# A change to a kernel

A Trainium2 kernel in raw Bass. Each change is traced through the code before it is run; then its result is given, and at the end why.

## The inputs

From the reference program:

~~~python
D_MODEL = 1024
BATCH = 1
SEQ = 256
DEPTH = 1
GRID_W = 64
CTX_LEN = 256
FNET_DIM = 512
FNET_GROUPS = 4
FNET_GROUP_DIM = FNET_DIM // FNET_GROUPS
HG_DIM = 512
HG_HEADS = 4
HG_HEAD_DIM = HG_DIM // HG_HEADS
HG_CHUNK = 16
D_FF = 2816
CONV_K = 3
N_MOD = 6
EPS = 1e-6
OFF_FNET = 0
OFF_Q = OFF_FNET + FNET_DIM
OFF_FF = OFF_Q + HG_DIM
OFF_FB = OFF_FF + HG_DIM
OFF_I = OFF_FB + HG_DIM
OFF_G = OFF_I + HG_DIM
OFF_GA = OFF_G + HG_DIM
OFF_GB = OFF_GA + D_MODEL
IN_DIM = OFF_GB + D_MODEL
N_MEM = 256
MIX_WIDTH = D_MODEL
POOL_WIDTH = MIX_WIDTH // 2
POOL_GROUPS = 4
POOL_GROUP_DIM = POOL_WIDTH // POOL_GROUPS
POOL_WINDOWS = (2, 4, 8, 16)
GLA_VALUE_WIDTH = MIX_WIDTH - POOL_WIDTH
GLA_KEY_WIDTH = GLA_VALUE_WIDTH // 2
GLA_HEADS = 4
GLA_DK = GLA_KEY_WIDTH // GLA_HEADS
GLA_DV = GLA_VALUE_WIDTH // GLA_HEADS
GLA_GATE_RANK = 16
GLA_GATE_NORMALIZER = 16.0
GLA_CHUNK = 64
OFF_Q_2 = POOL_WIDTH
OFF_K = OFF_Q_2 + GLA_KEY_WIDTH
OFF_V = OFF_K + GLA_KEY_WIDTH
def setup_inputs(seed=0):
    out = dict(first_inputs(seed))
    for name, value in second_inputs(seed + 1).items():
        if name != "x":
            out[name + "_2"] = value
    return out
def setup_inputs(seed=0):
    import zlib
    import numpy as np
    out = dict(_drawn_inputs(seed))
    spreads = {}
    factors = {'ctx': 3.802,
     'c_ctx': 3.253,
     'hg_lb': 8.0,
     'hg_onorm_g': 3.762,
     'ffn_conv_b': 7.614,
     'gk_b_2': 3.334,
     'gla_norm_w_2': 2.92,
     'norm_xattn_w_2': 8.0,
     'norm_mem_w_2': 6.968,
     'ffn_conv_b_2': 45.449,
     'norm_ffn_w_2': 8.0}
    for name, (base, spread) in spreads.items():
        noise = np.random.default_rng([zlib.crc32(name.encode()), seed]).standard_normal(out[name].shape)
        drawn = base * np.exp(spread * noise) if base else spread * noise
        out[name] = jnp.asarray(drawn.astype(out[name].dtype))
    for name, factor in factors.items():
        out[name] = (out[name] * factor).astype(out[name].dtype)
    return out
~~~

## The kernel

This version passes the check below. Parts that the changes do not touch are left out, as marked.

~~~python
import numpy as np
import concourse.bass as bass
from concourse import mybir
from contextlib import ExitStack
F32 = mybir.dt.float32
F32R = mybir.dt.float32r
U8 = mybir.dt.uint8
ALU = mybir.AluOpType
ACT = mybir.ActivationFunctionType
AX = mybir.AxisListType.X
KT = 8
L = 256
NFF = 22
RAW = 4
# ... lines 15 to 21 stand in the diff
VOFF = {}
_at = 0
for _n, _w in VEC:
    VOFF[_n] = _at
# ... lines 26 to 33 left out
class Queues:
    def __init__(self):
        self.ops = {e: [] for e in ("sync", "pe", "act", "dve", "pool")}
        self.count = {}
        self.marks = []
    def op(self, engine, fn, *after, signal=True):
        waits = {}
        def add(t):
            if t is None:
                return
            if isinstance(t, list):
                for x in t:
                    add(x)
            else:
                waits[t[0]] = max(waits.get(t[0], 0), t[1])
# ... lines 49 to 54 left out
        self.ops[engine].append((waits, fn, (engine, 1) if signal else None))
        return token
    def mark(self, name):
        self.marks.append((name, len(self.ops["pe"])))
    def dma(self, engine, sem, out, src, *after):
        self.count[sem] = self.count.get(sem, 0) + 16
        self.op(engine, lambda e: e.dma_start(out, src), *after, signal=False)
        waits, fn, _ = self.ops[engine][-1]
        self.ops[engine][-1] = (waits, fn, (sem, 16))
        return (sem, self.count[sem])
    def run(self, engine, eng, sems):
        seen = {}
        for waits, fn, inc in self.ops[engine]:
            for s, v in sorted(waits.items()):
                if seen.get(s, 0) < v:
                    eng.wait_ge(sems[s], v)
# ... lines 71 to 76 left out
        self.bufs, self.n, self.last = bufs, 0, [[] for _ in bufs]
    def take(self):
        i = self.n % len(self.bufs)
        self.n += 1
        last = self.last[i]
        assert last is not None, "a buffer is taken before it is given back"
        self.last[i] = None
        return i, self.bufs[i], last
    def give(self, i, *tokens):
        self.last[i] = list(tokens)
# ... lines 87 to 93 left out
    def load_more(self, upto=None):
        while self.plan is not None and self.loaded < (len(self.plan) if upto is None else upto):
            j = self.loaded
            if j >= RAW and j - RAW not in self.raw_free:
                return
            name, n, k0, k1, _ = self.plan[j]
            self.tok_load[j] = self.q.dma(
                "sync", f"w{j % RAW}", self.raw[:, j % RAW, 0:(k1 - k0) * 128],
                self.dram[name][n, :, k0 * 128:k1 * 128], self.raw_free.get(j - RAW))
            self.loaded += 1
# ... lines 104 to 127 left out
    def use(self, name, n, k0=0, k1=None, where="pool"):
        k1 = WEIGHTS[name][0] if k1 is None else k1
        i = len(self.used)
        self.used.append((name, n, k0, k1, where))
        if self.plan is None:
            z = self.hi[:, 0, :].rearrange("p (k n) -> p k n", k=8)
            return i, z, z, [], []
        assert self.plan[i] == self.used[i]
        self.load_more()
        self.split_more()
        s = self.hl_index[i] % HL
        hi = self.hi[:, s, :].rearrange("p (k n) -> p k n", k=8)
        lo = self.lo[:, s, :].rearrange("p (k n) -> p k n", k=8)
        return i, hi, lo, [self.tok_split[i][0]], [self.tok_split[i][1]]
# ... lines 142 to 145 left out
def emit(q, W, D, M, banks):
    op = q.op
    lin_ring = Ring(banks[0:4])
    aux_ring = Ring(banks[4:8])
    sq_ring = Ring([M["sq"][:, i, :] for i in range(2)])
    ht_ring = Ring([M["ht"][:, i, :] for i in range(2)])
    rs_ring = Ring([M["rstd"][:, :]])
    vec, ident, ones, cst = M["vec"], M["ident"], M["ones"], M["cst"]
    xT = M["xT"]
    def col(name, i=0, n=1):
        return vec[:, VOFF[name] + i:VOFF[name] + i + n]
    def pe(fn, *after, signal=False):
        return op("pe", fn, *after, signal=signal)
    def mm(out, lhsT, rhs, start, stop, *after, signal=False, share=False):
        return op("pe", lambda e: e.matmul(out, lhsT, rhs, start=start, stop=stop, skip_group_check=share),
                  *after, signal=signal)
    def act(out, in_, func, *after, **kw):
        return op("act", lambda e: e.activation(out, in_, func, **kw), *after)
    def tt(out, a, b, alu, *after, eng="dve"):
        return op(eng, lambda e: e.tensor_tensor(out, a, b, alu), *after)
    def ts(out, a, s1, s2, o1, o2, *after, eng="dve"):
        if o2 is None:
            return op(eng, lambda e: e.tensor_scalar(out, a, s1, None, o1), *after)
        return op(eng, lambda e: e.tensor_scalar(out, a, s1, s2, o1, o2), *after)
    def stt(out, a, s, b, o1, o2, *after):
        return op("dve", lambda e: e.scalar_tensor_tensor(out=out, in0=a, scalar=s, in1=b, op0=o1, op1=o2),
                  *after)
    def copy(out, a, *after, eng="dve"):
        return op(eng, lambda e: e.tensor_copy(out, a), *after)
    def memset(ap, v, *after, eng="dve"):
        return op(eng, lambda e: e.memset(ap, v), *after)
    def halves(hi, lo, src, *after, eng="dve", src2=None):
        a = act(hi, src, ACT.Copy, *after)
        b = tt(lo, src if src2 is None else src2, hi.bitcast(F32), ALU.subtract, a, *after, eng=eng)
        return [a, b]
    def lin(name, n, ps, xh, xl, x_tok, bank_free, k0=0, k1=None, first=True, last=True, where="pool"):
        k1 = WEIGHTS[name][0] if k1 is None else k1
        i, wh, wl, t_hi, t_lo = W.use(name, n, k0, k1, where)
        for k in range(k0, k1):
            a, z = first and k == k0, last and k == k1 - 1
            mm(ps, wh[:, k - k0, :], xh(k), a, False, t_hi, x_tok(k)[:1], bank_free if a else None)
            mm(ps, wl[:, k - k0, :], xh(k), False, False, t_lo)
# ... lines 188 to 196 stand in the diff
                ps = banks_[m // 2][:, (m % 2) * 256:(m % 2) * 256 + 256]
                for k4 in range(4):
                    k = 4 * half + k4
                    first, last = k == 0, k == KT - 1
                    mm(ps, xh(k, m), wh[:, k4, :], first and m % 2 == 0, False, t_hi, x_tok(k),
                       frees[m // 2] if first else None, share=True)
                    mm(ps, xh(k, m), wl[:, k4, :], False, False, t_lo, share=True)
                    t = mm(ps, xl(k, m), wh[:, k4, :], False, last, signal=m == count - 1 and k4 == 3, share=True)
            W.done(i, t)
        return t
    class Stats:
        def __init__(self, count, n):
            self.b, self.ps, self.free = aux_ring.take()
            self.count, self.n, self.i = count, n, 0
        def add(self, src, *after):
            s, sq, free = sq_ring.take()
            t = act(sq[:, 0:self.n], src, ACT.Square, free, *after)
            self.i += 1
            last = self.i == self.count
            m = mm(self.ps[:, 0:self.n], ones[:, :], sq[:, 0:self.n], self.i == 1, last, t, t_ones,
                   self.free if self.i == 1 else None, signal=True)
            sq_ring.give(s, m)
            self.t = m
            return t
        def add2(self, src, src2, after, after2):
            s, sq, free = sq_ring.take()
            act(sq[:, 0:L], src, ACT.Square, free, after)
            t = act(sq[:, L:2 * L], src2, ACT.Square, after2)
            self.i += 1
# ... lines 226 to 233 stand in the diff
            r, rs, free = rs_ring.take()
            t = act(rs[:, 0:self.n], self.ps[:, 0:self.n], ACT.Sqrt, self.t, t_cst, free,
                    scale=scale, bias=cst[:, eps_col:eps_col + 1])
            aux_ring.give(self.b, t)
            t = op("dve", lambda e: e.reciprocal(rs[:, 0:self.n], rs[:, 0:self.n]), t)
            return r, rs[:, 0:self.n], t
    def rcol_at(rs, t_rs, out):
        b, ps, free = aux_ring.take()
        for m in range(2):
            t = pe(lambda e, m=m: e.transpose(ps[:, m * 128:m * 128 + 128], rs[:, m * 128:m * 128 + 128], ident[:, :]),
                   t_rs, t_id, free, signal=True)
        t_misc["rcol"] = copy(out, ps[:, 0:256:128], t)
        aux_ring.give(b, t_misc["rcol"])
    t_misc = {}
    t_cb = []
    mod, amul = M["mod"], M["amul"]
    cb, cbx, junk, ada_buf = M["cb"], M["cbx"], M["junk"], M["ada_buf"]
    slot_free = {}
    def ada_load(engine, j, slot):
        t_misc["load", j] = (slot, q.dma(engine, f"a{slot}", ada_buf[:, slot, :], D["adaT"][j, :, :],
                                         slot_free.get(slot)))
    def ada_sum(j, who, out, c_rows, *after):
        slot, t = t_misc["load", j]
        t = op("dve", lambda e: e.tensor_tensor_reduce(out, ada_buf[:, slot, :], c_rows, 1.0, 0.0, ALU.mult,
# ... lines 258 to 285 stand in the diff
        if j >= end:
            return
        ada_at[0] += 1
        slot = t_misc["load", j][0]
        t = ada_sum(j, 0, ada_buf[:, slot, :], cb[:, :])
        if j + 2 < end:
            ada_load("sync", j + 2, slot)
        t_misc["ada"] = t
        if j % 8 == 7:
            t_misc["mod", j // 8] = tt(mod[:, j - 7:j + 1, 0], mod[:, j - 7:j + 1, 0], col("ada_b", j - 7, 8),
# ... lines 296 to 314 stand in the diff
    t_cst = memset(cst[:, 1:2], 1.0)
    def lb(h):
# ... lines 317 to 386 stand in the diff
    a0, a1 = col("hg_lb", 0, 4), col("hg_lb", 4, 4)
    t = tt(lbs[:, 0:4], a0, a1, ALU.max, t_vec)
    t0 = tt(lbs[:, 4:8], a0, lbs[:, 0:4], ALU.subtract, t)
    t1 = tt(lbs[:, 8:12], a1, lbs[:, 0:4], ALU.subtract, t)
    t = act(lbs[:, 4:12], lbs[:, 4:12], ACT.Exp, t0, t1)
    t2 = tt(lbs[:, 0:4], lbs[:, 4:8], lbs[:, 8:12], ALU.add, t, t1)
    t2 = op("dve", lambda e: e.reciprocal(lbs[:, 0:4], lbs[:, 0:4]), t2)
    t2 = tt(lbs[:, 12:16], lbs[:, 4:8], lbs[:, 0:4], ALU.mult, t2)
# ... lines 395 to 401 stand in the diff
        return hcl[:, k, 0:L]
    def ht_(k):
        return hc_tok[k]
    q.mark("w_in")
    f, kk, V = M["f"], M["kk"], M["V"]
    t_f = {}
    for j in range(8):
        d, h = j // 4, j % 4
        b, ps, free = lin_ring.take()
        t = lin("w_in", IN_FF + j, ps[:, :], lambda k: hch[:, k, :], lambda k: hcl[:, k, :], ht_, free)
        s, sg, fs = sq_ring.take()
# ... lines 413 to 419 stand in the diff
        ada_step()
    t_k = t_f[1, 3]
    for n in range(2):
        (ba, pa, fa), (bb, pb, fb) = lin_ring.take(), lin_ring.take()
        t = lin_tok("w_in_t", 2 + n, [pa, pb], lambda k, m: hch[:, k, m * 128:m * 128 + 128],
                    lambda k, m: hcl[:, k, m * 128:m * 128 + 128], ht_, [fa, fb])
        for i, (b, ps) in enumerate(((ba, pa), (bb, pb))):
            t_V = act(V[:, 2 * i:2 * i + 2, n * 256:n * 256 + 256], ps[:, :].rearrange("p (m n) -> p m n", m=2),
                      ACT.Copy, t)
            lin_ring.give(b, t_V)
# ... lines 430 to 436 stand in the diff
        op("dve", lambda e, h=h: e.tensor_tensor_scan(
            suf[:, 0, h, 254::-1], f[:, 1, 0, h, 255:0:-1], one255, 1.0, ALU.mult, ALU.mult), t_f[0, h], t_one)
        t_suf = op("dve", lambda e, h=h: e.tensor_tensor_scan(
            suf[:, 1, h, 1:256], f[:, 1, 1, h, 0:255], one255, 1.0, ALU.mult, ALU.mult), t_f[1, h], t_one)
    t_kc = [tt(kk[:, 1, d, :, :], kk[:, 1, d, :, :], suf[:, d, :, :], ALU.mult, t_suf, t_k) for d in range(2)]
    q.mark("q")
    qx, Q2 = M["qx"], M["Q2"]
    for h in range(4):
        b, ps, free = lin_ring.take()
# ... lines 446 to 455 left out
    q.mark("ctxS")
    t_kcT = []
    for d in range(2):
        for s_ in range(2):
            b, ps, free = aux_ring.take()
            for h in range(4):
# ... lines 462 to 468 stand in the diff
    for d in range(2):
        b, ps, free = aux_ring.take()
        for h in range(4):
            for s_ in range(2):
                t = mm(ps[:, h * 128:h * 128 + 128], kcT[:, d, s_, h, :], V[:, 2 + s_, h * 128:h * 128 + 128],
                       s_ == 0, s_ == 1, t_kcT, t_V, free, signal=True)
# ... lines 475 to 477 left out
    gab, Gs, FN, t_gab = M["gab"], M["Gs"], M["FN"], {}
    def fill_gate(j):
        b, ps, free = lin_ring.take()
        t = lin("w_in", IN_GA + j, ps[:, 0:L], hx, hxl, ht_, free)
        t_gab[j] = act(gab[:, j, :], ps[:, 0:L], ACT.Sigmoid, t, t_S0_pe, t_misc["diag"])
        lin_ring.give(b, t_gab[j])
# ... lines 484 to 497 stand in the diff
            + [lambda j=j: fill_gate(j) for j in range(16)])
    def fillers(n):
        for _ in range(n):
            if fill:
                fill.pop(0)()
    A, Tt, mask = M["A"], M["T"], M["mask"]
# ... lines 504 to 518 left out
        b, ps, free = aux_ring.take()
# ... lines 520 to 534 left out
    t_upd, t_tot = [t_Q, t_ks], t_k
    for level in range(7):
        s = 1 << level
        for st_ in range(2):
            b, ps, free = aux_ring.take()
            for h in range(4):
# ... lines 541 to 544 left out
                t_sc = mm(block_cols(out, s, 0), kx[:, 1, h, tile], block_cols(Q2[:, 0, h, tile], s, 0),
                          True, True, signal=h == 3)
# ... lines 547 to 555 left out
        for buf, odd, tx, to in ((Q2[:, 1], 1, T[0], 0), (Q2[:, 0], 0, T[1], 1),
                                 (kx[:, 0], 0, T[0], 1), (kx[:, 1], 1, T[1], 0)):
# ... lines 558 to 562 left out
        t_upd, t_tot = u, tn
    T = tots(7)
    t_A2 = []
    for st_ in range(2):
        b, ps, free = aux_ring.take()
# ... lines 568 to 571 left out
        t_A2.append(copy(A[:, st_, :, (1 - st_) * 128:(1 - st_) * 128 + 128],
                         ps[:, :].rearrange("p (h n) -> p h n", h=4), t, t_kc))
        aux_ring.give(b, t_A2[-1])
    t_Qf = [tt(Q2[:, 1, :, 128:256], Q2[:, 1, :, 128:256], T[0][:, :, 0:1].broadcast_to((128, 4, 128)),
               ALU.mult, t, t_tot, t_upd),
            tt(Q2[:, 0, :, 0:128], Q2[:, 0, :, 0:128], T[1][:, :, 1:2].broadcast_to((128, 4, 128)),
# ... lines 578 to 589 stand in the diff
                t = stt(ht[:, 0:L], ps[:, j * L:j * L + L], gain(h), rs[:, j * L:j * L + L],
                        ALU.mult, ALU.mult, t_rs, free)
                t2 = tt(ht[:, 0:L], ht[:, 0:L], gate(h), ALU.mult, t, gate_tok(h))
# ... lines 593 to 599 stand in the diff
        b, ps, free = aux_ring.take()
        for j in range(2):
            h = 2 * n + j
            o = ps[:, j * L:j * L + L]
            hs = slice(h * 128, h * 128 + 128)
            mm(o, V[:, 0, hs], A[:, 0, h, :], True, False, t_A2, t_pick, free)
            mm(o, V[:, 1, hs], A[:, 1, h, :], False, False)
            mm(o, S0[:, 0, h, :], Q2[:, 1, h, :], False, False, t_Qf, t_S0)
# ... lines 608 to 613 stand in the diff
    dft, PP, fmh, fml = M["dft"], M["PP"], M["fmh"], M["fml"]
    fm_tok = []
    for g in range(4):
        b, ps, free = lin_ring.take()
        for m in range(2):
            t = mm(ps[:, :], FN[:, m, g * 128:g * 128 + 128], dft[:, m * 512:m * 512 + 512], m == 0, m == 1,
                   t_misc["fn", g], t_dft, free, signal=m == 1)
        t = act(PP[:, g, :], ps[:, :], ACT.Copy, t, t_hc_free)
        lin_ring.give(b, t)
        b, ps, free = lin_ring.take()
        mm(ps[:, 0:L], dft[:, 1024:1152], PP[:, g, 0:L], True, False, t, free)
        t = mm(ps[:, 0:L], dft[:, 1152:1280], PP[:, g, L:2 * L], False, True, signal=True)
# ... lines 626 to 631 stand in the diff
    over = [t_o, t_Qf, t_pick, t_A2]
    t_cb[:] = [act(cb[:, :], cb[:, :], ACT.Silu,
                   q.dma("sync", "l_cb2", cb[:, :], D["c_row"].broadcast_to((128, 1024)), over))]
    for slot in (4, 5):
        slot_free[slot] = over
        ada_load("sync", 36 + slot, slot)
    for j in range(8):
        ada_step(48)
        b, ps, free = lin_ring.take()
# ... lines 641 to 648 stand in the diff
        h, ht, free = ht_ring.take()
        t = tt(ht[:, 0:L], ps[:, 0:L], gab[:, 8 + j, :], ALU.mult, t, free, t_gab[8 + j])
        lin_ring.give(b, t)
# ... lines 652 to 658 stand in the diff
            b, ps, free = lin_ring.take()
            for n, (k0, k1) in enumerate(chunks):
                t = lin(name, j, ps[:, 0:L], xh, xl, x_tok, free, k0, k1, n == 0, n == len(chunks) - 1)
            if gate is None:
                t = tt(xT[:, j, :], ps[:, 0:L], xT[:, j, :], ALU.add, t, x_tok_old)
            else:
# ... lines 665 to 681 stand in the diff
        ri, rs, t_rs = st.rsqrt(1.0 / 1024, 0)
        out = []
        for k in range(KT):
            h, ht, free = ht_ring.take()
            t = stt(ht[:, 0:L], xT[:, k, :], gain(k), rs, ALU.mult, ALU.mult, t_rs, toks[k], free, extra)
            if shift is not None:
                t = ts(ht[:, 0:L], ht[:, 0:L], shift(k), None, ALU.add, None, t)
            out.append(halves(dst_hi[:, k, :], dst_lo[:, k, :], ht[:, 0:L], t, dst_free))
            ht_ring.give(h, *out[-1])
        rs_ring.give(ri, t)
        return out, t
    t_pe_now = ("pe", q.count["pe"])
# ... lines 694 to 699 stand in the diff
        g_tok = []
        chain, shut = {}, []
# ... lines 702 to 715 left out
        for i in range(NFF):
            ins = []
            for half in range(2):
# ... lines 719 to 724 left out
                t = act(acc, ps[:, 0:L], ACT.Identity, t, a_free, free0, scale=conv.weight(n, conv.centre),
                        bias=conv.bias(n))
# ... lines 727 to 733 left out
            for tap in conv.others:
                for half, (n, p, z, t, a, acc) in enumerate(ins):
                    dst, src = conv.shifted(acc, z, tap)
# ... lines 737 to 773 left out
    st, x_toks = ffn("up", "down", h2h, h2l, h2_tok, conv, pads, accs, sgs, M["gh"], M["gl"],
                     [t_pe_now, x_toks], lambda j: mod[:, 40 + j, 0:1], t_misc["mod", 5], t_xread)
    q.mark("x2norm")
    ri, rs, t_rs = st.rsqrt(1.0 / 1024, 0)
    st = Stats(KT, L)
    toks = []
# ... lines 780 to 795 left out
    B = M
# ... lines 797 to 806 left out
    gl_, zb, az, lg, cs2 = B["glow"], B["zb"], B["az"], B["lg"], B["cs2"]
    b, ps, free = lin_ring.take()
# ... lines 809 to 811 left out
    b, ps, free = lin_ring.take()
# ... lines 813 to 834 left out
        b, ps, free = lin_ring.take()
# ... lines 836 to 839 left out
        b, ps, free = lin_ring.take()
# ... lines 841 to 850 left out
    pp, V2, rg = B["pp"], B["V2"], B["rg"]
    for g in range(4):
        b, ps, free = lin_ring.take()
# ... lines 854 to 867 left out
        b, ps, free = lin_ring.take()
# ... lines 869 to 878 left out
    def pairs(key, ksl, query, qsl, *after):
        out = []
        for p in range(2):
            b, ps, free = aux_ring.take()
            for i in range(2):
                r = slice(64 * p, 64 * p + 64)
                t = mm(ps[:, i * 128:i * 128 + 128], key[r, i, ksl], query[r, i, qsl], True, True, after, free,
                       signal=i == 1)
# ... lines 887 to 900 left out
    for p, (b, ps, t) in enumerate(pairs(k128, slice(0, 128), q128, slice(0, 128), t_128)):
# ... lines 902 to 904 left out
        b, ps, free = lin_ring.take()
# ... lines 906 to 910 left out
    o_banks = []
    for n in range(2):
        b, ps, free = aux_ring.take()
        for j in range(2):
            h = 2 * n + j
            o = ps[:, j * L:j * L + L]
            hs = slice(h * 128, h * 128 + 128)
# ... lines 918 to 923 stand in the diff
        b, ps, free = lin_ring.take()
        t = mm(ps[:, 0:L], B["poolw"][:, g * 128:g * 128 + 128], pl[:, g, :], True, True, t_pl, t_pw, free,
               signal=True)
        h, ht, free = ht_ring.take()
        t = ts(ht[:, 0:L], ps[:, 0:L], col("pool_scale_2", g), None, ALU.mult, None, t, free)
# ... lines 929 to 936 stand in the diff
    q.mark("xattn")
    t_pe_now = ("pe", q.count["pe"])
    hm_tok, t_xread = norm_halves(st, lambda k: col("norm_xattn_w_2", k), x_toks, hmh, hml, t_pe_now)
    qT, E, PT, oh, ol, sm = B["qT"], B["E"], B["PT"], B["oh"], B["ol"], B["sm"]
# ... lines 941 to 945 left out
    def scores(h):
        b, ps, free = aux_ring.take()
        for s_ in range(2):
# ... lines 949 to 955 left out
        ei, ee, free = e_ring.take()
        for s_ in range(2):
            t_ex = act(ee[:, s_ * L:s_ * L + L], ps[:, s_ * L:s_ * L + L], ACT.Exp, t, free, free4,
                       scale=1.0 / 16, bias=nm[:, s_:s_ + 1], accum_out=su[:, s_:s_ + 1])
        aux_ring.give(b, t_ex)
        t = op("dve", lambda e: e.reciprocal(rc, su), t_ex)
        for s_ in range(2):
            t_pr = ts(ee[:, s_ * L:s_ * L + L], ee[:, s_ * L:s_ * L + L], rc[:, s_:s_ + 1], None, ALU.mult, None, t)
        soft[h] = (ei, ee, t_pr)
    def mix(h):
        ei, ee, t = soft.pop(h)
        b, ps, free = aux_ring.take()
        for m in range(2):
            for s_ in range(2):
                tp = pe(lambda e, o=ps[:, m * L + s_ * 128:m * L + s_ * 128 + 128],
                        i=ee[:, s_ * L + m * 128:s_ * L + m * 128 + 128]: e.transpose(o, i, ident[:, :]),
                        t, free, signal=True)
        e_ring.give(ei, tp)
        pi, pt, free = pt_ring.take()
        t = act(pt, ps[:, :], ACT.Copy, tp, free, free4)
        aux_ring.give(b, t)
        b, ps, free = lin_ring.take()
# ... lines 978 to 984 stand in the diff
        o_tok.extend([pair, pair])
        lin_ring.give(b, *pair)
    t_qT = []
    for h in range(4):
        for i in range(2):
            b, ps, free = lin_ring.take()
# ... lines 991 to 1000 stand in the diff
    q.mark("ffn2n")
    t_pe_now = ("pe", q.count["pe"])
    hf_tok, t_xread = norm_halves(st, lambda k: col("norm_ffn_w_2", k), x_toks, hmh, hml, t_pe_now)
    conv = Conv1()
    st, x_toks = ffn("up2", "down2", hmh, hml, hf_tok, conv, pads, accs, sgs, M["gh"], M["gl"],
                     [t_pe_now, x_toks], None, None, t_xread)
    q.mark("final")
    ri, rs, t_rs = st.rsqrt(1.0 / 1024, 0)
# ... lines 1009 to 1013 left out
def program(nc, D):
    with ExitStack() as ctx:
        def at(name, kb, shape, dt=F32):
            return nc.alloc_sbuf_tensor_at(name, shape, dt, offset=MEM0 + int(kb * 1024))
        M = {}
        def put(name, kb, shape, dt=F32):
            M[name] = at(name, kb, shape, dt)
        put("vec", 0, [128, NVEC])
        put("ident", 3.5, [128, 128])
        put("ones", 4, [128, 128])
# ... lines 1024 to 1030 stand in the diff
        put("sm", 11.75, [128, 32])
        put("xT", 12, [128, 8, L])
        put("kT", 20, [128, 8, L])
        put("vM", 28, [128, 2, 1024])
        put("raw", 36, [128, RAW, 1024])
        put("whi", 52, [128, HL, 1024], F32R)
        put("wlo", 68, [128, HL, 1024], F32R)
        put("sq", 84, [128, 2, 512])
        put("ht", 88, [128, 2, 512])
# ... lines 1040 to 1052 stand in the diff
        put("kk", Z + 48, [128, 2, 2, 4, L])
        put("T", Z + 56, [128, 2048])
        put("mh", Z + 48, [128, 8, L], F32R)
        put("ml", Z + 56, [128, 8, L], F32R)
        put("Q2", Z + 64, [128, 2, 4, L])
# ... lines 1058 to 1065 stand in the diff
        put("cb", Z + 72, [128, 1024])
        put("Gs", Z + 100, [128, 4, L])
        put("FN", Z + 104, [128, 2, 512])
# ... lines 1069 to 1109 left out
        banks = [ctx.enter_context(nc.psum_tensor(f"bank{i}", [128, 512], F32)) for i in range(8)]
# ... lines 1111 to 1115 left out
        _, first = compose(None)
        q, _ = compose(first.used)
        names = sorted({s for ops in q.ops.values() for _, _, inc in ops if inc for s in [inc[0]]})
        sems = {s: ctx.enter_context(nc.semaphore(f"s_{s}")) for s in names}
        block = ctx.enter_context(nc.Block())
        @block.sync
        def _(eng):
            q.run("sync", eng, sems)
        @block.tensor
        def _(eng):
            q.run("pe", eng, sems)
        @block.scalar
        def _(eng):
            q.run("act", eng, sems)
        @block.vector
        def _(eng):
            q.run("dve", eng, sems)
        @block.gpsimd
        def _(eng):
            q.run("pool", eng, sems)
def constants():
# ... lines 1137 to 1141 left out
    scale = 1.0 / np.sqrt(L * 128.0)
# ... lines 1143 to 1151 left out
    mask = np.concatenate(masks, axis=1).astype(np.float32)
# ... lines 1153 to 1155 left out
def kernel(**inputs):
# ... lines 1157 to 1176 left out
    w_in2 = np.concatenate([w2[:, 0:1536], w2[:, 1552:2064], w2[:, 1536:1552],
                            np.zeros((1024, 112), np.float32)], axis=1)
    arrays = {
        "vec": np.ascontiguousarray(np.concatenate([columns(n, w) for n, w in VEC], axis=1)),
        "xT": tokens(x["x"]), "ctxT": tokens(x["ctx"]), "memT": tokens(x["mem_2"]),
# ... lines 1182 to 1187 stand in the diff
        "w_in2_t": blocks_t(w2[:, 1024:1536]), "w_in": blocks(x["w_in"][0]),
        "w_a": blocks(x["w_a"][0]), "w_b": blocks(x["w_b"][0]), "w_out": blocks(x["w_out"][0]),
        "up": blocks(x["ffn_up"][0]), "down": blocks(x["ffn_down"][0]), "w_in2": blocks(w_in2),
# ... lines 1191 to 1195 left out
    D = {n: nc.dram_tensor(f"in_{n}", a.shape, mybir.dt.from_np(a.dtype), kind="ExternalInput").ap()
         for n, a in arrays.items()}
    D["out"] = nc.dram_tensor("out_y", (128, 8, L), F32, kind="ExternalOutput").ap()
# ... lines 1199 to 1202 left out
~~~

## The check

Each version is built for the chip and then run in the instruction-level simulator with its race detector on. The run must end, and the outputs must be finite and agree with the reference within bounds. A version can fail by a data race, a semaphore race, a deadlock, NaN or inf, wrong values, a read of memory that it has not written, or a refusal by the build. The simulator fills memory that was never written with NaN and refuses most reads of bytes that still belong to an earlier tile. The race detector takes semaphore waits and drains, with what follows from them, as order. Queue order serves between TensorE's matmuls and transposes, except in the row-tile case below; on another engine it does not order a compute instruction's write after an earlier compute instruction's read, whatever the distance. It also counts as data races, when nothing orders them, two engines on one PSUM bank and 32-partition quadrant, reads included; two matmuls from different row tiles of one tiling mode into one bank and quadrant; and two Pool instructions in which different Q7 cores both read or both write the same 16 partitions, the cores being counted from each operand's start partition. A wait on an engine's compute instruction covers its earlier compute instructions. Most reads of SBUF or PSUM bytes last written under another tensor's name are refused, padding included.

## Change 1, to the kernel above

~~~diff
--- before.py
+++ after.py
@@ -15,7 +15,7 @@
 HL = 4
 MEM0 = 16512
 EPS = 1e-6
-VEC = [("ada_b", 48), ("norm1_g", 8), ("norm2_g", 8), ("final_g", 8),
+VEC = [("c", 8), ("c_ctx", 8), ("ada_b", 48), ("norm1_g", 8), ("norm2_g", 8), ("final_g", 8),
        ("norm_mix_w_2", 8), ("norm_xattn_w_2", 8), ("norm_mem_w_2", 8), ("norm_ffn_w_2", 8),
        ("norm_final_w_2", 8), ("hg_onorm_g", 4), ("gla_norm_w_2", 1), ("hg_lb", 8), ("pool_scale_2", 4),
        ("gk_b_2", 2), ("ffn_conv_b", 44), ("ffn_conv_b_2", 44), ("ffn_conv_w", 396), ("ffn_conv_w_2", 132)]
@@ -188,9 +188,9 @@
             t = mm(ps, wh[:, k - k0, :], xl(k), False, z, x_tok(k), signal=k == k1 - 1)
         W.done(i, t)
         return t
-    def lin_tok(name, n, banks_, xh, xl, x_tok, frees):
+    def lin_tok(name, n, banks_, xh, xl, x_tok, frees, where="pool"):
         for half in range(2):
-            i, wh, wl, t_hi, t_lo = W.use(name, 2 * n + half)
+            i, wh, wl, t_hi, t_lo = W.use(name, 2 * n + half, where=where if half else "pool")
             wh, wl = (w.rearrange("p k n -> p (k n)").rearrange("p (k n) -> p k n", n=256) for w in (wh, wl))
             count = 2 * len(banks_)
             for m in range(count):
@@ -226,8 +226,8 @@
             self.t = mm(self.ps[:, :], ones[:, :], sq[:, :], self.i == 1, self.i == self.count, t, t_ones,
                         self.free if self.i == 1 else None, signal=True)
             sq_ring.give(s, self.t)
-        def rsqrt_to(self, out, scale, eps_col):
-            t = act(out, self.ps[:, 0:self.n], ACT.Sqrt, self.t, t_cst, scale=scale, bias=cst[:, eps_col:eps_col + 1])
+        def rsqrt_to(self, out, scale, eps_col, *free):
+            t = act(out, self.ps[:, 0:self.n], ACT.Sqrt, self.t, t_cst, free, scale=scale, bias=cst[:, eps_col:eps_col + 1])
             aux_ring.give(self.b, t)
             return op("dve", lambda e: e.reciprocal(out, out), t)
         def rsqrt(self, scale, eps_col):
@@ -258,28 +258,11 @@
                                                        ALU.add, mod[:, j, who:who + 1]), t, t_cb, after)
         slot_free[slot] = t
         return t
-    FIRST = [k + 8 * part for k in range(KT) for part in range(2)]
-    first_at = [0, 0]
-    def first_load(engine):
-        i = first_at[0]
-        if i < 16:
-            ada_load(engine, FIRST[i], i % 6)
-            first_at[0] += 1
-    def first_step():
-        i = first_at[1]
-        if i == 16:
-            return
-        first_at[1] += 1
-        j = FIRST[i]
+    def shift_step(j):
         t_misc["junk"] = ada_sum(j, 1, junk[:, :], cbx[:, :], t_misc.get("junk"))
-        t = ada_sum(j, 0, ada_buf[:, i % 6, :], cb[:, :], t_misc["junk"])
-        first_load("sync")
-        if i % 2:
-            k = i // 2
-            t = tt(mod[:, k:k + 9:8, :], mod[:, k:k + 9:8, :],
-                   vec[:, VOFF["ada_b"] + k:VOFF["ada_b"] + k + 9:8].unsqueeze(2).broadcast_to((128, 2, 2)),
-                   ALU.add, t)
-            t_misc["amul", k] = ts(amul[:, k, :], mod[:, k + 8, :], 1.0, col("norm1_g", k), ALU.add, ALU.mult, t)
+        t_misc["shift"] = ada_sum(j, 0, ada_buf[:, j % 6, :], cb[:, :], t_misc["junk"])
+        if j < 2:
+            ada_load("sync", j + 6, j)
     ada_at = [16]
     def ada_step(end=40):
         j = ada_at[0]
@@ -296,19 +279,21 @@
                                        ALU.add, t)
     t_cb0 = q.dma("act", "l_cb", M["cb"][:, :], D["c_row"].broadcast_to((128, 1024)))
     t_cbx0 = q.dma("act", "l_cbx", M["cbx"][:, :], D["cc_row"].broadcast_to((128, 1024)))
-    t_mem = [q.dma("act", f"l_mem{i}", M["memT"][:, 4 * i:4 * i + 4, :], D["memT"][:, 4 * i:4 * i + 4, :])
-             for i in range(2)]
     t_vec = q.dma("sync", "l_vec", vec[:, :], D["vec"])
-    first_load("sync")
-    first_load("sync")
-    W.load_more(2)
-    first_load("sync")
-    first_load("sync")
-    W.load_more()
-    first_load("sync")
-    first_load("sync")
-    t_x = q.dma("sync", "l_x", xT[:, :, :], D["xT"])
-    t_ctx = q.dma("sync", "l_ctx", M["ctxT"][:, :, :], D["ctxT"])
+    ada_sc, cs, arow = M["ada_sc"], M["cs"], M["arow"]
+    t_x, t_ctx, t_sc = [], [], []
+    def scale_load():
+        k = len(t_sc)
+        t_sc.append(q.dma("sync", f"l_sc{k}", ada_sc[:, k, :], D["ada"][k, :, :]))
+    for j in range(6):
+        ada_load("sync", j, j)
+        if j:
+            scale_load()
+        if 1 < j < 4:
+            i = j - 2
+            s = slice(4 * i, 4 * i + 4)
+            t_x.append(q.dma("sync", f"l_x{i}", xT[:, s, :], D["xT"][:, s, :]))
+            t_ctx.append(q.dma("sync", f"l_ctx{i}", M["ctxT"][:, s, :], D["ctxT"][:, s, :]))
     t_id = q.dma("sync", "l_id", ident[:, :], D["ident"])
     t_ones = memset(ones[:, :], 1.0)
     memset(cst[:, 0:1], EPS)
@@ -317,70 +302,77 @@
         return lbs[:, 12 + h:13 + h]
     def omlb(h):
         return lbs[:, 16 + h:17 + h]
+    act(cs[:, :, 0], col("c", 0, 8), ACT.Silu, t_vec)
+    t_cs = act(cs[:, :, 1], col("c_ctx", 0, 8), ACT.Silu, t_vec)
     t_cb.extend([act(v[:, :], v[:, :], ACT.Silu, t) for v, t in ((cb, t_cb0), (cbx, t_cbx0))])
-    q.mark("mem")
-    memT, mnh, mnl = M["memT"], M["mnh"], M["mnl"]
-    st = Stats(KT, L)
-    mn_tok = []
+    q.mark("mod")
+    hch, hcl, ctxT = M["hch"], M["hcl"], M["ctxT"]
+    rows = [lin_ring.take() for _ in range(2)]
+    st_x = Stats(KT, 2 * L)
     for k in range(KT):
-        st.add(memT[:, k, :], t_mem[k // 4])
-        h, ht, free = ht_ring.take()
-        t = act(ht[:, 0:L], memT[:, k, :], ACT.Copy, t_mem[k // 4], t_vec, free, scale=col("norm_mem_w_2", k))
-        mn_tok.append(halves(mnh[:, k, :], mnl[:, k, :], ht[:, 0:L], t, eng="pool"))
-        ht_ring.give(h, *mn_tok[-1])
-    t_mem_read = t
-    rs_mem = M["rs_mem"]
-    first_step()
-    first_step()
-    t_rs_mem = st.rsqrt_to(rs_mem[:, :], 1.0 / 1024, 0)
-    for _ in range(4):
-        first_step()
-    kT, vM = M["kT"], M["vM"]
-    hch, hcl, ctxT = M["hch"], M["hcl"], M["ctxT"]
-    t_kv = []
+        if k == 6:
+            W.load_more()
+        shift_step(k)
+        if k in (2, 3, 4):
+            scale_load()
+        for h in range(2):
+            b, ps, free = rows[h]
+            t_ada = mm(ps[0:2, :], cs[:, k, :], ada_sc[:, k, h * 512:h * 512 + 512], k == 0, k == KT - 1,
+                       t_sc[k], t_cs, free, signal=True)
+        st_x.add2(xT[:, k, :], ctxT[:, k, :], t_x[k // 4], t_ctx[k // 4])
+    for n, (b, ps, free) in enumerate(rows):
+        t_row = act(arow[:, n * 512:n * 512 + 512], ps[0:2, :], ACT.Copy, t_ada)
+        lin_ring.give(b, t_row)
+    ri, rs, t_rs = st_x.rsqrt(1.0 / 1024, 0)
+    b, ps, free = aux_ring.take()
+    for j in range(8):
+        t = pe(lambda e, j=j: e.transpose(ps[:, 2 * j:2 * j + 2], arow[:, j * 128:j * 128 + 128], ident[0:2, 0:2]),
+               t_row, t_id, free, signal=True)
+    t = tt(mod[:, 8:16, :], ps[:, 0:16].rearrange("p (j w) -> p j w", w=2),
+           col("ada_b", 8, 8).unsqueeze(2).broadcast_to((128, 8, 2)), ALU.add, t, t_vec)
+    aux_ring.give(b, t)
+    t_amul = stt(amul[:, :, :], mod[:, 8:16, :], 1.0, col("norm1_g", 0, 8).unsqueeze(2).broadcast_to((128, 8, 2)),
+                 ALU.add, ALU.mult, t)
+    t_shift = tt(mod[:, 0:8, :], mod[:, 0:8, :], col("ada_b", 0, 8).unsqueeze(2).broadcast_to((128, 8, 2)),
+                 ALU.add, t_misc["shift"], t_vec)
     hc_tok = []
-    def hc_step(k):
+    for k in range(KT):
         h, ht, free = ht_ring.take()
         toks = []
         for w, src in enumerate((xT, ctxT)):
             c = slice(w * L, w * L + L)
-            t = stt(ht[:, c], src[:, k, :], amul[:, k, w:w + 1], rs[:, c], ALU.mult, ALU.mult, t_rs,
-                    t_misc["amul", k], free)
-            t = act(ht[:, c], ht[:, c], ACT.Identity, t, bias=mod[:, k, w:w + 1])
-            toks.append(t)
+            t = stt(ht[:, c], src[:, k, :], amul[:, k, w:w + 1], rs[:, c], ALU.mult, ALU.mult, t_rs, t_amul, free)
+            toks.append(act(ht[:, c], ht[:, c], ACT.Identity, t, t_shift, bias=mod[:, k, w:w + 1]))
         hc_tok.append(halves(hch[:, k, :], hcl[:, k, :], ht, toks, eng="pool"))
         ht_ring.give(h, *hc_tok[-1])
-    st_x = Stats(KT, 2 * L)
-    rcol = M["rcol"]
-    for j in range(8):
+    rs_ring.give(ri, t)
+    ada_load("sync", 16, 4)
+    ada_load("sync", 17, 5)
+    memT, mnh, mnl, kT, vM = M["memT"], M["mnh"], M["mnl"], M["kT"], M["vM"]
+    rs_mem, rcol = M["rs_mem"], M["rcol"]
+    mn_tok, t_k0, t_kv = [], [], []
+    def mem_step(k, t_mem, free):
+        if k == 0:
+            t_misc["st"] = Stats(KT, L)
+        t_misc["st"].add(memT[:, k, :], t_mem)
+        h, ht, f_ = ht_ring.take()
+        t = act(ht[:, 0:L], memT[:, k, :], ACT.Copy, t_mem, f_, scale=col("norm_mem_w_2", k))
+        mn_tok.append(halves(mnh[:, k, :], mnl[:, k, :], ht[:, 0:L], t, free))
+        ht_ring.give(h, *mn_tok[-1])
+    def mem_key(j):
         b, ps, free = lin_ring.take()
         t = lin("wk", j, ps[:, 0:L], lambda k: mnh[:, k, :], lambda k: mnl[:, k, :], lambda k: mn_tok[k], free)
-        t_kv.append(act(kT[:, j, :], ps[:, 0:L], ACT.Copy, t))
+        t_k0.append(act(kT[:, j, :], ps[:, 0:L], ACT.Copy, t))
+        lin_ring.give(b, t_k0[-1])
+    def mem_value(n):
+        b, ps, free = lin_ring.take()
+        t = lin_tok("wv", n, [ps], lambda k, m: mnh[:, k, m * 128:m * 128 + 128],
+                    lambda k, m: mnl[:, k, m * 128:m * 128 + 128], lambda k: mn_tok[k], [free])
+        for m in range(2):
+            t_kv.append(act(vM[:, m, n * 256:n * 256 + 256], ps[:, m * 256:m * 256 + 256], ACT.Copy, t, t_misc["rcol"],
+                            scale=rcol[:, m:m + 1]))
         lin_ring.give(b, t_kv[-1])
-        if 1 <= j < 3:
-            for k in range(4 * j - 4, 4 * j):
-                st_x.add2(xT[:, k, :], ctxT[:, k, :], t_x, t_ctx)
-        if j == 0:
-            rcol_at(rs_mem, t_rs_mem, rcol[:, 0:2])
-            t_rcol = t_misc["rcol"]
-        if j == 3:
-            ri, rs, t_rs = st_x.rsqrt(1.0 / 1024, 0)
-        first_step()
-        if j >= 4:
-            hc_step(j - 4)
-    for n in range(4):
-        b, ps, free = lin_ring.take()
-        t_mn_pe = lin_tok("wv", n, [ps], lambda k, m: mnh[:, k, m * 128:m * 128 + 128],
-                          lambda k, m: mnl[:, k, m * 128:m * 128 + 128], lambda k: mn_tok[k], [free])
-        for m in range(2):
-            t = act(vM[:, m, n * 256:n * 256 + 256], ps[:, m * 256:m * 256 + 256], ACT.Copy, t_mn_pe, t_rcol,
-                    scale=rcol[:, m:m + 1])
-        t_kv.append(t)
-        lin_ring.give(b, t)
-        first_step()
-        hc_step(4 + n)
-    rs_ring.give(ri, hc_tok[-1][1])
-    t_msk = q.dma("sync", "l_msk", M["maskf"][:, :], D["mask"], hc_tok[-1], t_misc["junk"])
+    t_msk = q.dma("sync", "l_msk", M["maskf"][:, :], D["mask"], t_ada)
     t_msk = copy(M["mask"][:, :], M["maskf"][:, :], t_msk, eng="pool")
     t_dft = q.dma("sync", "l_dft", M["dft"][:, :], D["dft"])
     lbs = M["lbs"]
@@ -395,7 +387,7 @@
     t_lb = ts(lbs[:, 16:20], lbs[:, 12:16], -1.0, 1.0, ALU.mult, ALU.add, t2)
     ada_load("sync", 16, 4)
     ada_load("sync", 17, 5)
-    t_ctx_read = hc_tok[-1]
+    t_ctx_read = [hc_tok[-1], t_misc["shift"]]
     def hx(k):
         return hch[:, k, 0:L]
     def hxl(k):
@@ -413,7 +405,7 @@
         t = act(sg, ps[:, :], ACT.Sigmoid, t, fs)
         lin_ring.give(b, t)
         t = ts(f[:, :, d, h, :], sg.rearrange("p (w t) -> p w t", w=2), omlb(h), lb(h), ALU.mult, ALU.add,
-               t, t_lb, t_mem_read, t_ctx_read, mn_tok[-1])
+               t, t_lb, t_ctx_read)
         sq_ring.give(s, t)
         t_f[d, h] = ts(kk[:, :, d, h, :], f[:, :, d, h, :], -1.0, 1.0, ALU.mult, ALU.add, t)
         ada_step()
@@ -430,7 +422,7 @@
         for _ in range(4):
             ada_step()
     suf, kcT, S0 = M["suf"], M["kcT"], M["S0"]
-    memset(suf[:, 0, :, 255:256], 1.0, t_mn_pe)
+    memset(suf[:, 0, :, 255:256], 1.0, t_ada)
     t_one = memset(suf[:, 1, :, 0:1], 1.0)
     one255 = cst[:, 1:2].broadcast_to((128, 255))
     for h in range(4):
@@ -462,7 +454,7 @@
                 src = kk[:, 1, d, h, s_ * 128:s_ * 128 + 128]
                 t = pe(lambda e, o=ps[:, h * 128:h * 128 + 128], i=src: e.transpose(o, i, ident[:, :]),
                        t_kc, t_id, free, signal=h == 3)
-            t = act(kcT[:, d, s_, :, :], ps[:, :].rearrange("p (h n) -> p h n", h=4), ACT.Copy, t, t_mn_pe)
+            t = act(kcT[:, d, s_, :, :], ps[:, :].rearrange("p (h n) -> p h n", h=4), ACT.Copy, t)
             t_kcT.append(t)
             aux_ring.give(b, t)
     t_S0 = []
@@ -484,14 +476,15 @@
     def fill_g(h):
         b, ps, free = lin_ring.take()
         t = lin("w_in", IN_G + h, ps[:, 0:L], hx, hxl, ht_, free)
-        t = act(Gs[:, h, :], ps[:, 0:L], ACT.Sigmoid, t)
+        t = act(Gs[:, h, :], ps[:, 0:L], ACT.Sigmoid, t, t_msk)
         t_misc["g", h] = tt(Gs[:, h, :], ps[:, 0:L], Gs[:, h, :], ALU.mult, t)
         lin_ring.give(b, t_misc["g", h])
     def fill_fnet(n):
         b, ps, free = lin_ring.take()
         t = lin_tok("w_in_t", n, [ps], lambda k, m: hch[:, k, m * 128:m * 128 + 128],
                     lambda k, m: hcl[:, k, m * 128:m * 128 + 128], ht_, [free])
-        t = act(FN[:, :, n * 256:n * 256 + 256], ps[:, :].rearrange("p (m n) -> p m n", m=2), ACT.Copy, t)
+        t = act(FN[:, :, n * 256:n * 256 + 256], ps[:, :].rearrange("p (m n) -> p m n", m=2), ACT.Copy, t,
+                t_msk)
         t_misc["fn", 2 * n] = t_misc["fn", 2 * n + 1] = t
         lin_ring.give(b, t)
     fill = ([lambda h=h: fill_fnet(h) for h in range(2)] + [lambda h=h: fill_g(h) for h in range(4)]
@@ -578,12 +571,16 @@
                ALU.mult, t, t_tot, t_upd)]
     fillers(1)
     q.mark("readout")
-    def heads_norm(o_banks, gain, gate, gate_tok, dst_hi, dst_lo, dst_free):
-        toks = []
-        for n, (b, ps, t_o) in enumerate(o_banks):
+    def heads_stats(o_banks, bufs, *free):
+        out = []
+        for (b, ps, t_o), rs in zip(o_banks, bufs):
             st = Stats(1, 512)
             st.add(ps[:, :], t_o)
-            ri, rs, t_rs = st.rsqrt(1.0 / 128, 0)
+            out.append((st, rs))
+        return [(rs, st.rsqrt_to(rs, 1.0 / 128, 0, *free)) for st, rs in out]
+    def heads_norm(o_banks, stats, gain, gate, gate_tok, dst_hi, dst_lo, dst_free):
+        toks = []
+        for n, ((b, ps, t_o), (rs, t_rs)) in enumerate(zip(o_banks, stats)):
             for j in range(2):
                 h = 2 * n + j
                 hi_, ht, free = ht_ring.take()
@@ -593,7 +590,6 @@
                 toks.append(halves(dst_hi[:, h, :], dst_lo[:, h, :], ht[:, 0:L], t2, dst_free))
                 ht_ring.give(hi_, *toks[-1])
             aux_ring.give(b, t)
-            rs_ring.give(ri, t)
         return toks
     o_banks = []
     for n in range(2):
@@ -608,6 +604,7 @@
             t = mm(o, S0[:, 1, h, :], Q2[:, 0, h, :], False, True, signal=True)
         o_banks.append((b, ps, t))
     t_o = t
+    stats = heads_stats(o_banks, (M["hr"][:, 0, :], M["hr"][:, 1, :]), t_upd, t_Qf, t_o)
     fillers(99)
     t_hc_free = ("pe", q.count["pe"])
     q.mark("fourier")
@@ -626,6 +623,8 @@
         fm_tok.append(halves(fmh[:, g, :], fml[:, g, :], ps[:, 0:L], t, t_hc_free))
         lin_ring.give(b, *fm_tok[-1])
     ybh, ybl = M["ybh"], M["ybl"]
+    yb_tok = heads_norm(o_banks, stats, lambda h: col("hg_onorm_g", h), lambda h: Gs[:, h, :],
+                        lambda h: t_misc["g", h], ybh, ybl, t_hc_free)
     q.mark("merge")
     mh, ml = M["mh"], M["ml"]
     m_tok = []
@@ -641,8 +640,6 @@
         t = lin("w_a", j, ps[:, 0:L], lambda k: fmh[:, k, :], lambda k: fml[:, k, :], lambda k: fm_tok[k], free)
         t_gab[j] = tt(gab[:, j, :], ps[:, 0:L], gab[:, j, :], ALU.mult, t, t_gab[j])
         lin_ring.give(b, t_gab[j])
-    yb_tok = heads_norm(o_banks, lambda h: col("hg_onorm_g", h), lambda h: Gs[:, h, :],
-                        lambda h: t_misc["g", h], ybh, ybl, t_hc_free)
     for j in range(8):
         b, ps, free = lin_ring.take()
         t = lin("w_b", j, ps[:, 0:L], lambda k: ybh[:, k, :], lambda k: ybl[:, k, :], lambda k: yb_tok[k], free)
@@ -652,7 +649,7 @@
         t = tt(ht[:, 0:L], ht[:, 0:L], gab[:, j, :], ALU.add, t, t_gab[j])
         m_tok.append(halves(mh[:, j, :], ml[:, j, :], ht[:, 0:L], t, t_o, t_upd, t_Qf))
         ht_ring.give(h, *m_tok[-1])
-    def residual(name, xh, xl, x_tok, chunks, gate, gate_tok, x_tok_old):
+    def residual(name, xh, xl, x_tok, chunks, gate, gate_tok, x_tok_old, beside=None):
         st = Stats(KT, L)
         toks, kept = [], None
         for j in range(8):
@@ -665,17 +662,22 @@
                 t = stt(xT[:, j, :], ps[:, 0:L], gate(j), xT[:, j, :], ALU.mult, ALU.add, t, gate_tok, x_tok_old)
             lin_ring.give(b, t)
             toks.append(t)
+            if beside is not None:
+                beside(j)
             if kept is not None:
                 st.add(xT[:, kept, :], toks[kept])
             kept = j
         st.add(xT[:, 7, :], toks[7])
         return st, toks
     q.mark("w_out")
-    t_kv.append(tt(kT[:, :, :], kT[:, :, :], rs_mem[:, :].unsqueeze(1).broadcast_to((128, 8, L)), ALU.mult, t_kv))
+    t_mem = q.dma("sync", "l_mem", memT[:, :, :], D["memT"], t_o, t_upd, t_Qf, t_hc_free)
+    over = [("act", q.count["act"]), ("dve", q.count["dve"]), ("pool", q.count["pool"]), t_hc_free]
     ONE = [(0, 8)]
     DOWN = [(0, 8), (8, 16), (16, 22)]
     st, x_toks = residual("w_out", lambda k: mh[:, k, :], lambda k: ml[:, k, :], lambda k: m_tok[k], ONE,
-                          lambda j: mod[:, 16 + j, 0:1], t_misc["mod", 2], hc_tok[-1])
+                          lambda j: mod[:, 16 + j, 0:1], t_misc["mod", 2], hc_tok[-1],
+                          lambda j: mem_step(j, t_mem, over))
+    t_rs_mem = t_misc["st"].rsqrt_to(rs_mem[:, :], 1.0 / 1024, 0)
     t_amul = stt(amul[:, :, 0], mod[:, 32:40, 0], 1.0, col("norm2_g", 0, 8), ALU.add, ALU.mult,
                  t_misc["mod", 4])
     def norm_halves(st, gain, toks, dst_hi, dst_lo, dst_free, shift=None, extra=None):
@@ -694,6 +696,9 @@
     h2h, h2l = M["h2h"], M["h2l"]
     h2_tok, t_xread = norm_halves(st, lambda k: amul[:, k, 0:1], x_toks, h2h, h2l, t_pe_now,
                                   shift=lambda k: mod[:, 24 + k, 0:1], extra=[t_amul, t_misc["mod", 3]])
+    for j in range(4):
+        mem_key(j)
+    rcol_at(rs_mem, t_rs_mem, rcol[:, 0:2])
     def ffn(up, down, hh, hl, h_tok, conv, pads, accs, sgs, gh, gl, free0, gate, gate_tok, x_old):
         q.mark(up)
         pad_ring, acc_ring, sg_ring = Ring(pads), Ring(accs), Ring(sgs)
@@ -918,6 +923,7 @@
             mm(o, V2[:, 0, hs], A2[:, 0, a2(h), :], True, False, t_A2, t_pick, t_V2, free)
             t = mm(o, V2[:, 1, hs], A2[:, 1, a2(h), :], False, True, signal=True)
         o_banks.append((b, ps, t))
+    stats = heads_stats(o_banks, (B["zb"][:, :], B["az"][:, :]))
     cth, ctl = B["cth"], B["ctl"]
     ct_tok = []
     for g in range(4):
@@ -929,8 +935,12 @@
         lin_ring.give(b, t)
         ct_tok.append(halves(cth[:, g, :], ctl[:, g, :], ht[:, 0:L], t, free3))
         ht_ring.give(h, *ct_tok[-1])
-    ct_tok += heads_norm(o_banks, lambda h: col("gla_norm_w_2"), lambda h: rg[:, h, :],
+    ct_tok += heads_norm(o_banks, stats, lambda h: col("gla_norm_w_2"), lambda h: rg[:, h, :],
                          lambda h: t_misc["r", h], cth[:, 4:8, :], ctl[:, 4:8, :], free3)
+    for j in range(4, 8):
+        mem_key(j)
+    t_kv.append(tt(kT[:, :, :], kT[:, :, :], rs_mem[:, :].unsqueeze(1).broadcast_to((128, 8, L)), ALU.mult, t_k0,
+                   t_rs_mem))
     q.mark("w_out2")
     st, x_toks = residual("w_out2", lambda k: cth[:, k, :], lambda k: ctl[:, k, :], lambda k: ct_tok[k], ONE,
                           None, None, t_xread)
@@ -978,7 +988,7 @@
         for i in range(2):
             for m in range(2):
                 t2 = mm(ps[:, i * L:i * L + L], vM[:, m, (2 * h + i) * 128:(2 * h + i) * 128 + 128],
-                        pt[:, m * L:m * L + L], m == 0, m == 1, t, free, signal=i == 1 and m == 1)
+                        pt[:, m * L:m * L + L], m == 0, m == 1, t, t_kv, free, signal=i == 1 and m == 1)
         pt_ring.give(pi, t2)
         pair = halves(oh[:, 2 * h:2 * h + 2, :].rearrange("p a b -> p (a b)"),
                       ol[:, 2 * h:2 * h + 2, :].rearrange("p a b -> p (a b)"), ps[:, :], t2, free4)
@@ -991,10 +1001,10 @@
             t = lin("wq", 2 * h + i, ps[:, 0:L], mh_, ml_, lambda k: hm_tok[k], free)
             t_qT.append(act(qT[:, 2 * h + i, :], ps[:, 0:L], ACT.Copy, t, free4))
             lin_ring.give(b, t_qT[-1])
-        if h >= 2:
-            mix(h - 2)
         scores(h)
-    mix(2)
+        if h:
+            mix(h - 1)
+        mem_value(h)
     mix(3)
     st, x_toks = residual("wo", lambda k: oh[:, k, :], lambda k: ol[:, k, :], lambda k: o_tok[k], ONE,
                           None, None, t_xread)
@@ -1024,7 +1034,8 @@
         put("mask", 4.5, [128, 1280], U8)
         put("cst", 5.75, [128, 2])
         put("dft", 6, [128, 1280])
-        put("rcol", 11, [128, 4])
+        put("cs", 11, [128, 8, 2])
+        put("rcol", 11.0625, [128, 4])
         put("mod", 11.125, [128, 48, 2])
         put("amul", 11.5, [128, 8, 2])
         put("lbs", 11.625, [128, 20])
@@ -1040,13 +1051,16 @@
         put("rstd", 92, [128, 512])
         Z = 94
         put("maskf", Z + 100, [128, 1280])
-        put("rs_mem", Z + 112, [128, L])
+        put("rs_mem", 10, [128, L])
         put("ada_buf", Z + 48, [128, 6, 1024])
-        put("junk", Z + 100, [128, 1024])
-        put("cbx", Z + 104, [128, 1024])
+        put("ada_sc", Z + 76, [128, 8, 1024])
+        put("junk", Z + 32, [128, 1024])
+        put("cbx", Z + 36, [128, 1024])
+        put("arow", Z + 108, [2, 1024])
+        put("hr", Z + 32, [128, 2, 512])
         put("hch", Z, [128, 8, 512], F32R)
         put("hcl", Z + 16, [128, 8, 512], F32R)
-        put("memT", Z + 32, [128, 8, L])
+        put("memT", Z + 36, [128, 8, L])
         put("ctxT", Z + 40, [128, 8, L])
         put("f", Z + 32, [128, 2, 2, 4, L])
         put("A", Z + 40, [128, 2, 4, L])
@@ -1058,8 +1072,8 @@
         put("qx", Z + 72, [128, 4, L])
         put("V", Z + 76, [128, 4, 512])
         put("gab", Z + 84, [128, 16, L])
-        put("mnh", Z + 84, [128, 8, L], F32R)
-        put("mnl", Z + 92, [128, 8, L], F32R)
+        put("mnh", Z + 97.5, [128, 8, L], F32R)
+        put("mnl", Z + 105.5, [128, 8, L], F32R)
         put("kcT", Z + 84, [128, 2, 2, 4, 128])
         put("suf", Z + 92, [128, 2, 4, L])
         put("ksum", Z + 92, [128, 4, L])
@@ -1182,6 +1196,7 @@
         "pool_w": np.ascontiguousarray(x["pool_w_2"][0].transpose(1, 0, 2).reshape(128, 512)),
         "gk_w2": np.ascontiguousarray(x["gk_w2_2"][0]),
         "wk": blocks(x["xattn_wkv_2"][0][:, 0:1024]), "wv": blocks_t(x["xattn_wkv_2"][0][:, 1024:2048]),
+        "ada": np.ascontiguousarray(x["ada_w"][0][:, 1024:2048].reshape(8, 128, 1024)),
         "c_row": np.ascontiguousarray(x["c"]), "cc_row": np.ascontiguousarray(x["c_ctx"].reshape(1, 1024)),
         "adaT": np.ascontiguousarray(x["ada_w"][0].T.reshape(48, 128, 1024)),
         "w_in_t": blocks_t(np.concatenate([x["w_in"][0][:, 0:512], x["w_in"][0][:, 2048:2560]], axis=1)),
~~~

### Trace

1. The diff, hunk by hunk.
 - `VEC` gains `c` and `c_ctx`, 16 columns.
 - `lin_tok` gains `where`; `rsqrt_to` gains `*free`.
 - `first_load`/`first_step` are replaced by `shift_step`, which uses `junk`, `mod` and slots 0 to 5.
 - The start loads become six adaT blocks, `l_sc0..4` into `ada_sc`, and halves of x and ctx.
 - A "mod" section adds matmuls into `ps[0:2, :]` of two lin banks, then `arow`, transposes, `t_amul` and `t_shift`. The hc loop follows it, and then loads of 16 and 17 into slots 4 and 5.
 - The memory branch becomes `mem_step`, `mem_key` and `mem_value`, run later.
 - `t_ctx_read`, the waits on `f`, `suf` and `kcT`, and the waits of `Gs` and `FN` on `t_msk` change.
 - `heads_stats` splits off from `heads_norm`, with buffers `hr`, `zb` and `az`.
 - `residual` gains `beside`; `mix` waits on `t_kv`.
 - Addresses of `cs`, `rcol`, `rs_mem`, `ada_sc`, `junk`, `cbx`, `arow`, `hr`, `memT`, `mnh` and `mnl` change. The array `ada` is added.

2. Small space. The `VEC` widths sum to 747 before and 763 now. `vec` has 3.5 KB, or 896 floats, so it fits. `cs` is 64 bytes at 11 and ends at 11.0625, where the 16-byte `rcol` starts; `mod` is at 11.125. How `columns` handles `c` is left out.

3. Top of the arena. `mnl` starts at Z+105.5 and is 8 KB, ending at 94+113.5 = 207.5 KB, or 212480 bytes. Adding 16512 gives 228992, against 224 KiB = 229376. It fits with 384 bytes over.

4. Early layout in KB from Z: `hch` 0-16, `hcl` 16-32, `junk` 32-36, `cbx` 36-40, `ctxT` 40-48, `ada_buf` 48-72, `cb` 72-76, `ada_sc` 76-108, `arow` 108-112. None overlap.

5. Scale matmuls. For k=0 each row bank gets `start=True` and for k=7 `stop=True`. Scale loads: j=1..5 issue l_sc0..4, and k=2,3,4 issue l_sc5..7, so `t_sc[k]` exists at every k (k=3 needs index 3, k=7 needs index 7). `cs[:, k, :]` is [128, 2] fp32 and the output is 2 partitions by 512 columns, one bank. Legal, and each group has its own bank.

6. Row to columns. `arow` is copied by ScalarE after `t_ada`. Eight transposes write `ps[:, 2*j:2*j+2]` with `ident[0:2, 0:2]`, behind `t_row` and `t_id`. The add into `mod[:, 8:16, :]` waits for the last transpose. `t_amul` waits on that add.

7. Shift columns. `shift_step(0)` waits a0 >= 16, sums twice, then loads block 6 into slot 0 behind `slot_free[0]`. `shift_step(1)` does the same for block 7 in slot 1. `shift_step(6)` waits a0 >= 32, `shift_step(7)` a1 >= 32. Slots 4 and 5 are read at k=4 and 5 behind a4 >= 16 and a5 >= 16. `t_shift` waits for the last sum.

8. Slots 4 and 5 next. After the hc loop the new lines `ada_load("sync", 16, 4)` and `ada_load("sync", 17, 5)` run. They take `slot_free[4]` and `slot_free[5]`, the VectorE sums of `shift_step(4)` and `shift_step(5)`. a4's promised count rises to 32. Were the older two lines removed? The hunk that changes `t_ctx_read` keeps, as context after `t_lb`, the same `ada_load("sync", 16, 4)` and `ada_load("sync", 17, 5)`. So they run again, and a4's count rises to 48.

9. What orders the second load of slot 4 behind the first? `ada_load` passes only `slot_free.get(slot)`, and `slot_free` is set solely in `ada_sum` at this stage. No `ada_sum` runs between the two, so the second DMA waits on the same old VectorE token, which `seen` drops as already met. On the sync queue between them stand `l_msk`, waiting for `t_ada` (PE), and `l_dft`. Neither waits on a4. The first wait on a4 after the loads is in `ada_step`, on VectorE, for the newest token, 48, and comes after both. Two DMAs thus write Z+64 to Z+68 with no order between them, and two more write Z+68 to Z+72. The Trainium skill's DMA page says that DMAs through the same engine or queue are not ordered, only the completion semaphore orders them.

10. Does equal data excuse it? Both copies carry the same adaT block, so values would come out right, but two unordered writes of the same bytes are still a race. Is it a semaphore race as well? The wait is for 48, which needs both full increments of 16, and nothing waits for 32. So that suspicion closes.

11. `f` over `junk`, `cbx` and `ctxT`: the write waits for `hc_tok[-1]` (ScalarE and Pool) and `t_misc["shift"]`. The last ctxT square precedes on ScalarE, and the last `stt` is behind the ScalarE token. Covered.

12. `maskf` at Z+100-105 over `ada_sc`: its DMA waits for `t_ada`, the last PE read. `Gs` and `FN` over `maskf` wait on `t_msk`, by then the Pool copy. `V` and `kcT` are written by ScalarE behind later PE tokens, and `suf` waits on `t_ada`.

13. `rs_mem` at 10-11 overlies `dft` columns 1024 to 1279. Its Sqrt waits on a stats matmul issued after the fourier reads on PE, so those are covered.

14. `mnh` at Z+97.5 overlies the tail of `gab`, plus `Gs` and `FN`. `mem_step` passes `over`, the counts of ScalarE, VectorE and Pool after the merge, which covers those reads. `memT` at Z+36-44 waits for `t_o`, `t_upd`, `t_Qf` and `t_hc_free`; `hr` ends at Z+36. Layouts of the ffn buffers are left out.

15. Attention: at h=1 `mix(0)` runs after `mem_value(0)`, and `mix(3)` after `mem_value(3)`. Each head's value columns exist, and `t_kv` is waited for.

16. Weighing: the doubled loads of blocks 16 and 17 are unordered writes on every schedule, because no wait on a4 or a5 lies between them. They come early, before the w_in phase. The left-out layouts are a lesser doubt. The forecast is a data race between the two DMAs into `ada_buf` slot 4, and likewise slot 5.

Verdict before the run: it fails with a data race (chance of passing: 8 in 100).

### Result

The version read memory that it had not written, or went out of bounds.

~~~text
RuntimeError: Attempt to read data for psum tensor bank5 (id: 6) accessed memory that's uninitialized
~~~

## Trying a fix

The message says that a read of `bank5` met bytes never written. `aux_ring` holds banks 4 to 7: `st_x` takes `bank4`, and the row-to-column transposes take `bank5`. The reader is the add into `mod[:, 8:16, :]`. Step 6 missed that the new `lambda e, j=j: e.transpose(ps[:, 2 * j:2 * j + 2], ...)` binds only `j`. `run` calls it after `emit` has ended, when `ps` names the last bank that `emit` took; the add's operand was fixed at once. So `bank5` stays unwritten. A repair can bind the output slice when the operation is queued, as the printed `kcT` transposes do; `rcol_at` is safe, its `ps` being local to each call. Steps 8 and 9's doubled loads of blocks 16 and 17 are mended too, keeping the earlier pair.

~~~diff
--- before.py
+++ after.py
@@ -327,5 +327,5 @@
     b, ps, free = aux_ring.take()
     for j in range(8):
-        t = pe(lambda e, j=j: e.transpose(ps[:, 2 * j:2 * j + 2], arow[:, j * 128:j * 128 + 128], ident[0:2, 0:2]),
+        t = pe(lambda e, j=j, o=ps[:, 2 * j:2 * j + 2]: e.transpose(o, arow[:, j * 128:j * 128 + 128], ident[0:2, 0:2]),
                t_row, t_id, free, signal=True)
     t = tt(mod[:, 8:16, :], ps[:, 0:16].rearrange("p (j w) -> p j w", w=2),
@@ -386,6 +386,4 @@
     t2 = tt(lbs[:, 12:16], lbs[:, 4:8], lbs[:, 0:4], ALU.mult, t2)
     t_lb = ts(lbs[:, 16:20], lbs[:, 12:16], -1.0, 1.0, ALU.mult, ALU.add, t2)
-    ada_load("sync", 16, 4)
-    ada_load("sync", 17, 5)
     t_ctx_read = [hc_tok[-1], t_misc["shift"]]
     def hx(k):
~~~

With the slice bound, the eight transposes fill columns 0 to 15 of `bank5`, which the add reads behind the last one's token. With one load pair left, a4 and a5 reach 32 at blocks 16 and 17, each load behind the last sum that used its slot. No space total changes. The run ended early, so the later overlays of `mnh`, `mnl`, `memT` and `rs_mem` are untested and remain the main risk. Chance of passing: 77 in 100.

The patched version passed the check.

The run confirms the two hunks together; neither was tested alone, so the race of the doubled loads is not proven, and the patched version was not run on a chip. Binding the slice cures the fault and adds no order. More exactly than the try put it, the unbound `ps` names the bank last bound to it in `emit`'s own body; helpers such as `mix` and `mem_value` take banks later, under a `ps` of their own. Dropping the later load pair gives up nothing, since the earlier pair brings the same blocks. The run also clears the later overlays that the forecast left open. The printed code shows no other place to mend.

## Why change 1 failed

The deciding rule comes from the code: `op` only stores a function and `run` calls it later, so a name left free in it is looked up then. Before the change no transposes stood here, and the kept ones that are printed bound their slices or used a local that is not rebound.

A chip would be harmed too (not run): the scale columns would come from whatever `bank5` held. By the Trainium skill's PSUM page that is zeros for the first kernel of a fresh process and otherwise what an earlier kernel left, since nothing resets the data within a process. The transposes would write into another bank.

The trace in hindsight. Step 6 went wrong: "Eight transposes write `ps[:, 2*j:2*j+2]`" took `ps` to be the bank just taken, and never asked when the lambda body runs. The printed code showed it: `self.ops[engine].append((waits, fn, ...))` only stores `fn`, and the kept transposes in the `kcT` loop and `mix` bind `o=ps[...]` as defaults. `mm` is safe because `out` is its argument.

Steps 8 to 10 found a separate defect: blocks 16 and 17 are loaded twice with no wait on a4 or a5 between. The DMA page supports that these writes are unordered, and both would carry equal data. No run shows this race: the first ended with the error on the PSUM read. The patched version drops the second pair, so it does not have it. Step 16 rested its forecast on this race alone and named the left-out layouts as the lesser doubt, so the fault that the run met was not among its doubts.

To carry over. When a change adds a lambda to a list of deferred instructions, check every free name in its body, not just the loop index, for a later rebinding in the enclosing function, and compare it with the bank or buffer the consumer captured at once.
